# A change to a kernel

A Trainium2 kernel in raw Bass. Each change is traced through the code before it is run; then its result is given, and at the end why.

## The inputs

From the reference program:

~~~python
D_MODEL = 1024
BATCH = 1
SEQ = 128
DEPTH = 2
DEC_BATCH = 1
DEC_SEQ = 512
PAST_LEN = 128
GRID_W = 64
N_MIXERS = 2
N_DA = (DEPTH + 1) // 2
N_ML = DEPTH // 2
DA_HEADS = 8
DA_DK = 64
DA_DV = 2 * DA_DK
DA_QK = DA_HEADS * 2 * DA_DK
DA_V = DA_HEADS * DA_DV
ML_HEADS = 4
ML_DK = D_MODEL // 2 // ML_HEADS
ML_DV = D_MODEL // ML_HEADS
ML_QK = ML_HEADS * ML_DK
ML_V = ML_HEADS * ML_DV
ML_GATES = 2 * 2 * ML_HEADS
ML_IN = 2 * ML_QK + 2 * ML_V + ML_GATES
ML_CHUNK = 64
CONV_W = 3
D_FF = 2816
Q_BLOCK = 128
ROPE_THETA = 10000.0
ALPHA = (2 * DEPTH) ** 0.25
BETA = (8 * DEPTH) ** -0.25
EPS = 1e-5
kernel_name = 'hybrid_diffattn_mlstm_dit_step'
~~~

The reference program's inputs, by name, type and shape:

~~~text
x_prompt: float32 [1, 128, 1024]
x_sample: float32 [1, 512, 1024]
c: float32 [1, 1024]
cache_k: float32 [1, 1, 128, 8, 2, 64]
cache_v: float32 [1, 1, 128, 8, 128]
state_C: float32 [1, 1, 2, 4, 128, 256]
state_n: float32 [1, 1, 2, 4, 128]
state_m: float32 [1, 1, 2, 4]
c_ctx: float32 [1024]
ada_w: float32 [2, 1024, 6144]
ada_b: float32 [2, 6144]
ln_g: float32 [2, 2, 1024]
ln_b: float32 [2, 2, 1024]
da_w_qkv: float32 [1, 1024, 3072]
da_lam: float32 [1, 4, 64]
da_subln: float32 [1, 128]
da_w_o: float32 [1, 1024, 1024]
ml_w_in: float32 [1, 1024, 3088]
ml_conv_w: float32 [1, 3, 1024]
ml_conv_b: float32 [1, 1024]
ml_b_gate: float32 [1, 16]
ml_norm_w: float32 [1, 4, 256]
ml_w_out: float32 [1, 1024, 1024]
ffn_w_up: float32 [2, 1024, 5632]
ffn_conv_w: float32 [2, 3, 5632]
ffn_conv_b: float32 [2, 5632]
ffn_w_down: float32 [2, 2816, 1024]
~~~

## The kernel

This version passes the check below. Parts that the changes do not touch are left out, as marked.

~~~python
import math
from contextlib import ExitStack
import numpy as np
import concourse.bass as bass
from concourse import mybir
F32 = mybir.dt.float32
F32R = mybir.dt.float32r
ALU = mybir.AluOpType
ACT = mybir.ActivationFunctionType
AX = mybir.AxisListType
P = 128
D = 1024
KT = D // P
# ... lines 14 to 16 left out
TP = CTX + LAT
HALF = TP // 2
DFF = 2816
GH = DFF // P // 2
WMAX = GH * P
DA_HEADS, DK = 8, 64
ML_HEADS, MDK, MDV = 4, 128, 256
# ... lines 24 to 47 left out
V_M0 = V_N0 + 2 * ML_HEADS
V_BG = V_M0 + 2 * ML_HEADS
# ... lines 50 to 52 left out
U_QKV = 0
U_WO = U_QKV + 3 * DA_HEADS
U_FFN0 = U_WO + KT
U_MLIN = U_FFN0 + 2 * (2 * GH + KT)
U_MLOUT = U_MLIN + 6 * ML_HEADS
U_FFN1 = U_MLOUT + KT
U_END = U_FFN1 + 2 * (2 * GH + KT)
# ... lines 60 to 65 stand in the diff
ADDS = LAST - 1
PIECES = ((0, 0, L0, 0, 0), (0, L0, HALF, L0, 1), (1, 0, HALF, HALF, 1))
SPANS = ((C0, C0 + CTX, 0), (L0, L0 + LAT, 1))
def _turn_uses():
# ... lines 70 to 83 left out
def _ml_uses():
    order = [("a", 0), ("a", 1), ("g", 0)]
    for h in range(ML_HEADS):
# ... lines 87 to 95 left out
        if h + 1 < ML_HEADS:
            order.append(("a", 2 * h + 2))
    order += [("t", 5 * ML_HEADS - 1), ("c", ML_HEADS - 1), ("s", ML_HEADS - 1)]
    return {u: n for n, u in enumerate(order)}
MUSE = _ml_uses()
def _ml_unit(what, h):
    if what in "qk":
        return (0 if h == 0 else 6 * h - 2) + "qk".index(what)
    o = 4 if h < ML_HEADS - 1 else 2
    return 2 + 6 * h + (int(what[1]) if what[0] == "v" else o + int(what[1]))
ML_ORDER = [at for _, at in sorted((_ml_unit(what, h), 6 * h + c) for h in range(ML_HEADS)
                                   for c, what in enumerate(("q", "k", "v0", "v1", "o0", "o1")))]
GCOL = ((0, 4), (32, 12), (64, 0), (96, 8))
def hybrid_step(nc, a, o):
    ctx = ExitStack()
    with ctx:
# ... lines 112 to 115 left out
        def sem(name):
            return ctx.enter_context(nc.semaphore(name))
        X = sb("X", [P, KT, TP])
        Hh = sb("Hh", [P, KT, TP], F32R)
        Hl = sb("Hl", [P, KT, TP], F32R)
        wraw = [sb(f"wraw{k}", [P, WMAX]) for k in range(2)]
        whi = [sb(f"whi{k}", [P, WMAX], F32R) for k in range(2)]
        wlo = [sb(f"wlo{k}", [P, WMAX], F32R) for k in range(2)]
# ... lines 124 to 133 left out
        nst = sb("nst", [P, 2, ML_HEADS])
# ... lines 135 to 141 left out
        with ExitStack() as s:
# ... lines 143 to 149 left out
            with ExitStack() as g:
                wnh = sb("wnh", [P, D], F32R, g)
                wnl = sb("wnl", [P, D], F32R, g)
# ... lines 153 to 161 left out
        with ExitStack() as s:
            O32 = sb("O32", [P, KT, TP], F32, s)
# ... lines 164 to 181 left out
        with ExitStack() as s:
            O32m = sb("O32m", [P, KT, TP], F32, s)
# ... lines 184 to 199 left out
            c0 = sb("c0", [P, 2, MDV], F32, s)
            cst = c0
            ab = sb("ab", [P, 2, 3 * P], F32, s)
            am = sb("am", [P, 2, 5 * P], F32, s)
            gq = sb("gq", [P, 16, 2, ML_HEADS], F32, s)
# ... lines 205 to 218 left out
            gr = [O32m[0:GR, k, :] for k in range(6)]
# ... lines 220 to 237 left out
            mS = ps("mS", [P, 2, 512], s)
            mT = ps("mT", [P, 2, 512], s)
            mO = ps("mO", [P, 2, 512], s)
        vec_in, const_in, rope_in, ckv_in, swapped = (
# ... lines 242 to 247 stand in the diff
        aw_landed = [sem(f"aw_landed{k}") for k in range(AS)]
        xin = [sem(f"xin{j}") for j in range(KT)]
        fw_landed = [sem(f"fw_landed{k}") for k in range(FS)]
        fw_used, frow_copied, frow_turned = sem("fw_used"), sem("frow_copied"), sem("frow_turned")
        mods_ready = sem("mods_ready")
        mur_ready, side_ready = sem("mur_ready"), sem("side_ready")
        coef_ready, x_scaled = sem("coef_ready"), sem("x_scaled")
        aw_used = sem("aw_used")
        row_copied, row_turned = sem("row_copied"), sem("row_turned")
        cond_ready, cond_padded, ones_ready = sem("cond_ready"), sem("cond_padded"), sem("ones_ready")
        h32_ready, h_hi, h_ready = sem("h32_ready"), sem("h_hi"), sem("h_ready")
        o_ready, x_ready = sem("o_ready"), sem("x_ready")
        sx_ready, mu_done, musq_ready, sq_ready, ss_ready, va_done, var_ready, rstd_ready, rstd_psum, xn_ready = (
            sem(n) for n in ("sx_ready", "mu_done", "musq_ready", "sq_ready", "ss_ready", "va_done", "var_ready", "rstd_ready",
                             "rstd_psum", "xn_ready"))
        conv_ready, silu_ready, prod_ready, g_hi, g_ready = (
            sem(n) for n in ("conv_ready", "silu_ready", "prod_ready", "g_hi", "g_ready"))
        out_done, y_ready = sem("out_done"), sem("y_ready")
        lam_prod, lam_exp = sem("lam_prod"), sem("lam_exp")
        sc_done, nmax_ready, exp_ready, att_ready = (sem(n) for n in ("sc_done", "nmax_ready", "exp_ready", "att_ready"))
        t_full, t_free = sem("t_full"), sem("t_free")
        at_hi = sem("at_hi")
        roped, qk_hi, qk_ready, v_hi = (sem(n) for n in ("roped", "qk_hi", "qk_ready", "v_hi"))
        kv_out = [sem("k_out"), sem("v_out")]
        ck_split, sc_part = sem("ck_split"), sem("sc_part")
        ckc_hi = sem("ckc_hi")
        o_full, o_free, osq_ready, onorm, rms_ready = (
            sem(n) for n in ("o_full", "o_free", "osq_ready", "onorm", "rms_ready"))
        (wg_in, wg_clear, tri_in, wgh_ready, wg_ready, g_done, g_copied, ax_ready, ln_ready, lf_ready, a_ready, gm_ready, gx_ready,
         gq_ready, ab_ready, mt_full, mt_free, ms_done, ma_ready, mk_ready, me_ready, mat_hi, mo_full, mo_free,
         msq_ready, mrstd, mconv, msilu, mq_hi, ml_split, mc_hi, c0_in, c0_split, mv_full, mv_hi, mv_lo, c_out, mout_done, sig_ready) = (
            sem(n) for n in (
# ... lines 280 to 286 left out
        def loop(eng, n, body):
            with eng.Fori(0, n) as i:
                body(i)
        @block.sync
        def _(sp):
            sp.dma_start(vec[:, :], a["vecs"]).then_inc(vec_in, 16)
            sp.dma_start(ident[:, :], a["mats"][:, 0]).then_inc(const_in, 16)
            def load(src, pair, k, width, first=False):
                if not first:
                    sp.wait_ge(w_lo, 2 * pair + k - 1)
                sp.dma_start(wraw[k][:, 0:width], src).then_inc(w_landed[k], 16)
# ... lines 298 to 302 left out
            def load_block(n, first=False):
                for k in range(FS):
                    if not first:
# ... lines 306 to 308 left out
            def load_qkv(v):
                load(a["w_qkv"][v], v // 2, v % 2, D, first=v < 2)
            def load_run(w, base, n, width, at=0):
                def body(i):
                    load_pair(w, base, i, width, at)
                loop(sp, n // 2, body)
            def load_pair(w, base, i, width, at):
                for k in range(2):
                    load(w[bass.ds(2 * i + k + at, 1)].rearrange("a p n -> p (a n)"), base // 2 + i, k, width)
            def swap(n, w):
                sp.wait_ge(pj_copied, 3 * n + w + 1)
# ... lines 320 to 342 left out
            for v in range(6, U_WO + 2):
                load(a["w_qkv"][v] if v < U_WO else a["w_wo"][v - U_WO], v // 2, v % 2, D)
                if v % 3 < 2:
                    swap(v // 3 - 1, v % 3)
            load_run(a["w_wo"], U_WO + 2, KT - 2, D, at=2)
            def load_ffn(layer, base):
                for half in range(2):
                    b = base + half * (2 * GH + KT)
                    at = (2 * layer + half) * 2 * GH
                    if layer:
                        load_run(a["w_up"], b, 2 * GH, D, at=at)
                    else:
                        for i in range(3):
                            load_pair(a["w_up"], b, i, D, at)
                        if half == 0:
                            sp.wait_ge(tile_done, b + 3)
                        load_block(7 * half, first=half == 0)
                        with sp.Fori(3, 9) as i:
                            load_pair(a["w_up"], b, i, D, at)
                            load_block(i + (7 * half - 2))
                        for i in range(9, GH):
                            load_pair(a["w_up"], b, i, D, at)
# ... lines 365 to 368 left out
            for v, at in enumerate(ML_ORDER):
                load(a["w_mlin"][at], (U_MLIN + v) // 2, v % 2, D)
            load_run(a["w_mlout"], U_MLOUT, KT, D)
# ... lines 372 to 381 left out
            sp.wait_ge(c_out, 32 * ML_HEADS)
        @block.gpsimd
        def _(pool):
            nc.gpsimd.memset(ones[:, :], 1.0)
            nc.gpsimd.memset(mean_w[:, :], 1.0 / D).then_inc(ones_ready, 1)
            def split_run(base, n, width):
                def body(i):
                    for k in range(2):
                        pool.wait_ge(w_hi, base + 2 * i + k + 1)
                        nc.gpsimd.tensor_tensor(wlo[k][:, 0:width], wraw[k][:, 0:width],
                                                whi[k][:, 0:width].bitcast(F32), ALU.subtract).then_inc(w_lo, 1)
                loop(pool, n // 2, body)
            def split_ffn(base, n, first):
# ... lines 395 to 402 stand in the diff
                split_run(base + first + KT, 2 * GH - first - KT, D)
# ... lines 404 to 421 stand in the diff
                    add_square(n, j)
            def add_square(n, j):
                pool.wait_ge(sq_ready, KT * n + j + 1)
                if j == 1:
# ... lines 426 to 431 left out
            def h_lo(inst):
                for j in range(KT):
                    pool.wait_ge(h_hi, KT * inst + j + 1)
                    nc.gpsimd.tensor_tensor(Hl[:, j, :], h32[j % 2][:, :], Hh[:, j, :].bitcast(F32), ALU.subtract).then_inc(h_ready, 1)
# ... lines 436 to 438 left out
            def split_one(v, width):
                pool.wait_ge(w_hi, v + 1)
                nc.gpsimd.tensor_tensor(wlo[v % 2][:, 0:width], wraw[v % 2][:, 0:width],
                                        whi[v % 2][:, 0:width].bitcast(F32), ALU.subtract).then_inc(w_lo, 1)
            split_one(0, D)
            split_one(1, D)
            for j in range(KT):
# ... lines 446 to 452 stand in the diff
            split_ffn(U_FFN0, 1, 2)
            split_run(U_MLIN, 2, D)
            h_lo(3)
            for j in range(KT):
# ... lines 457 to 463 stand in the diff
            split_ffn(U_FFN1, 3, 2)
            pool.wait_ge(mur_ready, 1)
            for j in SIDE:
                x = X[:, j, :]
                nc.gpsimd.tensor_tensor(x, x, ss[:, :], ALU.subtract)
                pool.drain()
                if j == SIDE[0]:
                    pool.wait_ge(rstd_ready, 4)
                nc.gpsimd.tensor_tensor(x, x, rs[:, :, :].rearrange("p a b -> p (a b)"), ALU.mult).then_inc(side_ready, 1)
# ... lines 473 to 484 stand in the diff
                        pe.wait_ge(*read)
                for j in ks:
                    wh, wl = (w[:, j * P:(j + 1) * P] for w in spare or (whi[k], wlo[k]))
                    for n in terms:
                        w, x = ((wh, hi), (wl, hi), (wh, lo))[n]
                        for c in range(2):
                            last = mm(out[:, c, 0:HALF], w, x[:, j, c * HALF:(c + 1) * HALF],
# ... lines 492 to 497 stand in the diff
                    pe.wait_ge(h_hi, KT * inst + j + 1)
                    for k in range(2):
                        tile(pair, k, [j], pairs=2, read=reads[k], terms=(0, 1))
                    pe.wait_ge(ready, base + j + 1)
                    for k in range(2):
                        tile(pair, k, [j], pairs=2, terms=(2,))
# ... lines 504 to 528 left out
            def layer_norm_stats(n):
# ... lines 530 to 537 left out
                pe.wait_ge(pj_added, 2 + KT * (RUNS[n] + 1))
# ... lines 539 to 545 left out
            def ffn(layer, base, h_inst):
                for half in range(2):
                    b = base + half * (2 * GH + KT)
                    def up(i, spare=None):
                        for k in range(2):
                            tile(b // 2 + i, k, FULL, pairs=2, read=(pj_copied, copied + 2 * i + k - 1), spare=None if k else spare)
                    copied, added = 3 * DA_HEADS + (2 * layer + half) * 2 * GH + layer * 6 * ML_HEADS, KT * (1 + 2 * layer + half + layer)
                    pe.wait_ge(pj_added, added + 2)
                    if half == 0:
                        first_pair(b // 2, h_ready, KT * h_inst, (0, 2, 3, 5)[h_inst])
                        up(1, (wnh, wnl))
# ... lines 557 to 559 left out
                    if layer:
                        with pe.Fori(2, GH) as i:
# ... lines 562 to 571 left out
                    def down(i):
                        for k in range(2):
                            tile((b + 2 * GH) // 2 + i, k, range(GH), GH, (Gh, Gl), pairs=2, read=(pj_added, added + 2 * i + k + 1))
                    d = (b + 2 * GH) // 2
                    for k, js in ((0, range(GH - 1)), (1, range(4)), (0, (GH - 1,)), (1, range(4, GH))):
                        for j in js:
                            pe.wait_ge(g_ready, GH * (2 * layer + half) + j + 1)
                            tile(d, k, [j], GH, (Gh, Gl), pairs=2, read=(pj_copied, copied + 2 * GH - 1 + k))
                    with pe.Fori(1, KT // 2) as i:
# ... lines 581 to 586 left out
            def qkv(v, ks):
                tile(v // 2, v % 2, ks)
# ... lines 589 to 645 left out
            def turn_v(h):
                pe.wait_ge(pj_copied, 3 * h + 3)
# ... lines 648 to 652 left out
                last.then_inc(t_full, 1)
            def head(h):
                nxt, nxt2, prev, last = h + 1 < DA_HEADS, h + 2 < DA_HEADS, h > 0, h + 1 == DA_HEADS
                q, k, v, q2 = (3 * h + 3 + c for c in range(4))
# ... lines 657 to 663 stand in the diff
                if prev:
                    turn(h - 1, 4)
                if nxt:
                    qkv(k, [0, 1])
# ... lines 668 to 676 left out
                if last:
                    wo([0, 1])
# ... lines 679 to 685 left out
                if last:
                    wo([2, 3])
# ... lines 688 to 693 left out
                if last:
                    wo([4])
                scores(h, 4)
                if nxt2:
# ... lines 698 to 704 stand in the diff
                    rms(h - 1)
                if nxt2:
                    qkv(q2, [4, 5, 6])
            first_pair(0, h_ready, 0, 0)
# ... lines 709 to 723 left out
            def out_unit(k, ks):
                if k:
                    pe.wait_ge(exp_ready, 5 * DA_HEADS)
                for j in ks:
                    pe.wait_ge(h_hi, KT + j + 1)
                    tile(U_WO // 2, k, [j], pairs=2, read=(pj_added, 2), terms=(0, 1))
                    pe.wait_ge(o_ready, j + 1)
                    tile(U_WO // 2, k, [j], pairs=2, terms=(2,))
            out_unit(1, [0])
            turn(DA_HEADS - 1, 4)
            out_unit(1, [1, 2])
            values_lat(DA_HEADS - 1)
            out_unit(1, [3, 4])
# ... lines 737 to 748 stand in the diff
            flatT = mT[:, :, :].rearrange("p a b -> p (a b)")
            flatO = mO[:, :, :].rearrange("p a b -> p (a b)")
            def m_wait(use):
                if MUSE[use] > 0:
                    pe.wait_ge(mt_free, MUSE[use])
            def unit(what, h, ks, terms=(0, 1, 2)):
                v = U_MLIN + _ml_unit(what, h)
                tile(v // 2, v % 2, ks, read=(pj_copied, MCOP + _ml_unit(what, h)), terms=terms)
            def gates(j, terms):
                for n in terms:
                    x, w = ((Hh, wgh), (Hh, wgl), (Hl, wgh))[n]
# ... lines 760 to 763 left out
            def rows(h, d):
                pe.wait_ge(a_ready, 1)
                m_wait(("a", 2 * h + d))
                r = slice(32 * d, 32 * d + ML_HEADS)
                pick_h = ident[r, 32 * d + h:32 * d + h + 1].to_broadcast([ML_HEADS, P])
# ... lines 769 to 797 left out
            def m_turn_v(h, w):
                pe.wait_ge(pj_copied, MCOP + _ml_unit(f"v{w}", h) + 1)
                if w:
                    pe.wait_ge(mv_lo, 2 * h + 1)
                elif h > 0:
# ... lines 803 to 811 left out
            def m_values(h, part):
# ... lines 813 to 819 left out
                for w in range(2):
                    dv = slice(w * P, (w + 1) * P)
                    if part == 0:
                        terms = [(mVh[:, 4, dv], mVl[:, 4, dv], mAph[:, :], mApl[:, :])]
                    else:
                        terms = [(mVh[:, c, dv], mVl[:, c, dv], mAh[:, c, :], mAl[:, c, :]) for c in range(4)]
                        terms += [(mCh[:, d, dv], mCl[:, d, dv], mAh[:, 4 + d, :], mAl[:, 4 + d, :]) for d in range(2)]
                    for c, (vh, vl, th, tl) in enumerate(terms):
                        for n, (v_, t_) in enumerate(((vh, th), (vh, tl), (vl, th))):
                            last = mm(mO[:, w, 0:P if part == 0 else 2 * P], v_, t_, start=(c == 0 and n == 0),
                                      stop=(c == len(terms) - 1 and n == 2))
# ... lines 831 to 849 left out
                        last = mm(mT[:, c, 0:HALF], ones[:, :], sq, start=(w == 0), stop=(w == 1))
                last.then_inc(mt_full, 1)
            def m_head(h):
                prev, last = h > 0, h + 1 == ML_HEADS
# ... lines 854 to 860 stand in the diff
                    unit("v0", h, range(0, 5))
                    rows(h, 1)
                    unit("v0", h, range(5, 8))
                    m_scores(h, 0)
# ... lines 865 to 871 left out
                    early(0, range(0, 3))
                    m_turn_v(h, 0)
                    m_mean(h - 1)
                    early(0, range(3, 8))
                    m_turn_v(h, 1)
                else:
                    unit("v0", h, FULL)
# ... lines 879 to 885 left out
                    early(0, range(0, 2))
                    m_turn_k(h)
                    early(0, range(2, 4))
# ... lines 889 to 891 left out
                    early(0, range(4, 8))
                m_scores(h, 2)
                m_turn(h, 1)
                early(1, range(0, 3))
# ... lines 896 to 898 left out
                early(1, range(3, 5))
                m_states(h)
                early(1, range(5, 8))
                m_scores(h, 3)
                m_turn(h, 2)
                if last:
                    m_values(h, 1)
# ... lines 906 to 912 stand in the diff
                    m_mean(h)
                    out(1, range(2, 6))
                    m_square_sum(h)
                    first_pair(U_MLOUT // 2, o_ready, KT, 4, js=(6, 7))
                else:
# ... lines 918 to 922 left out
                    unit("o1", h, FULL)
                    rows(h + 1, 0)
            pe.wait_ge(wg_ready, 1)
            pe.wait_ge(pj_added, 2 + 3 * KT)
            for j in range(KT):
                pe.wait_ge(h_hi, KT * 3 + j + 1)
# ... lines 929 to 931 left out
                g_last = gates(j, (2,))
                if j == KT - 1:
                    g_last.then_inc(g_done, 1)
                unit("q", 0, [j], (2,))
# ... lines 936 to 942 stand in the diff
        @block.scalar
        def _(act):
            fn = nc.scalar.activation
            def split(pair, k, width=D, guard=True):
                act.wait_ge(w_landed[k], 16 * (pair + 1))
                if guard:
                    act.wait_ge(tile_done, 2 * pair + k - 1)
                nc.scalar.copy(whi[k][:, 0:width], wraw[k][:, 0:width]).then_inc(w_hi, 1)
            def evac(pair, k, dst, pairs=1):
                act.wait_ge(tile_done, 2 * pair + k + 1)
                nc.scalar.copy(dst.rearrange("p (a b) -> p a b", a=2), pj[k if pairs == 2 else 0][:, :, 0:HALF]
                               ).then_inc(pj_copied, 1)
            def h_build(inst, n):
                for j in range(KT):
# ... lines 957 to 962 left out
                    nc.scalar.copy(Hh[:, j, :], h32[j % 2][:, :]).then_inc(h_hi, 1)
            def square(n, j):
                act.wait_ge(pj_added, 2 + KT * RUNS[n] + j + 1)
# ... lines 966 to 968 left out
            def layer_norm(n):
                nc.scalar.preload_act_table_set("natural_log_exp_and_others")
                act.wait_ge(mu_done, n + 1)
                fn(rs[:, :, :], st_mu[:, :, 0:HALF], ACT.Square).then_inc(musq_ready, 1)
                act.wait_ge(var_ready, n + 1)
                fn(rs[:, :, :].rearrange("p a b -> p (a b)"), sx[:, 0:TP], ACT.Ln)
                act.drain()
# ... lines 976 to 984 stand in the diff
                    square(n, j)
            def out_tiles(base, width=D, last_width=D):
                def body(i):
                    for k in range(2):
                        split(base // 2 + i + 1, k, width)
                loop(act, KT // 2 - 1, body)
                if last_width:
                    for k in range(2):
                        split(base // 2 + KT // 2, k, last_width)
            def ffn(layer, base, last=False):
                for half in range(2):
                    b = base + half * (2 * GH + KT)
# ... lines 997 to 1004 stand in the diff
                        if half or not isinstance(i, int) or i > 0:
                            split(b // 2 + i + 1, 0, width)
                        evac(b // 2 + i, 1, fus[1][:, :], pairs=2)
                        split(b // 2 + i + 1, 1, width)
# ... lines 1009 to 1012 left out
                        nc.scalar.copy(g, fpr[:, :]).then_inc(g_hi, 1)
                    body(0)
                    with act.Fori(1, GH - 1) as i:
                        body(i)
                    body(GH - 1, WMAX)
                    b += 2 * GH
                    if half:
                        acc_tiles(b, 2 * layer + 1, WMAX, 0 if last else D)
# ... lines 1021 to 1024 left out
            def build(j):
# ... lines 1026 to 1031 left out
                nc.scalar.copy(Hh[:, j, :], h32[j % 2][:, :]).then_inc(h_hi, 1)
# ... lines 1033 to 1050 left out
            def turned(h, st):
                act.wait_ge(t_full, USE["t", 5 * h + st] + 1)
                if st == 0:
                    nc.scalar.copy(Aph[:, :], psT[:, 0, 0:CTX]).then_inc(at_hi, 1)
                else:
                    i = QT[st]
                    nc.scalar.copy(Ah[:, :, i * P:(i + 1) * P], psT[:, :, :].rearrange("p a b -> p (a b)")[:, 0:5 * P].rearrange(
# ... lines 1058 to 1064 left out
            def copy_kv(n, which, dst):
# ... lines 1066 to 1070 left out
                evac(v // 2, v % 2, dst[:, :], pairs=2 if v == 1 else 1)
# ... lines 1072 to 1074 left out
            def q_hi(n):
                act.wait_ge(roped, 2 * n + 1)
                nc.scalar.copy(Qh[n % 2][:, :], h32[0][:, :]).then_inc(qk_hi, 1)
            def cache_hi(n):
                act.wait_ge(ckv_in, 32 * (n + 1))
                nc.scalar.copy(Kh[n % 2][:, L0 + LAT:KW], ckv[:, 0, :])
                nc.scalar.copy(Vh[n % 2][:, 4, :], ckv[:, 1, :]).then_inc(ckc_hi, 1)
            def k_hi(n):
                act.wait_ge(roped, 2 * n + 2)
                nc.scalar.copy(Kh[n % 2][:, 0:L0 + LAT], h32[1][:, 0:L0 + LAT]).then_inc(qk_hi, 1)
            def values_hi(h):
                act.wait_ge(t_full, USE["v", h] + 1)
                t = psT[:, :, :].rearrange("p a b -> p (a b)")[:, 0:5 * P].rearrange("p (c q) -> p c q", c=5)
                nc.scalar.copy(Vh[h % 2][:, 0:4, :], t[:, 0:4, :])
                nc.scalar.copy(Vh[h % 2][:, 5, :], t[:, 4, :]).then_inc(v_hi, 1)
            def output_hi(src, done, tiles, per=1):
                for j in tiles:
                    act.wait_ge(done, j // per + 1)
                    nc.scalar.copy(Hh[:, j, :], src[:, j, :]).then_inc(h_hi, 1)
            def o_out(h, span, w):
                act.wait_ge(o_full, 2 * h + w + 1)
                nc.scalar.copy(O32[:, h, span[0]:span[1]], psO[:, 0:span[1] - span[0]]).then_inc(o_free, 1)
            def o_square(h):
                act.drain()
                fn(ss[:, :], O32[:, h, :], ACT.Square).then_inc(osq_ready, 1)
# ... lines 1100 to 1104 left out
            def head(h):
# ... lines 1106 to 1114 left out
                else:
                    act.wait_ge(tile_done, 3 * DA_HEADS)
                    output_hi(O32, onorm, (0, 1))
# ... lines 1118 to 1127 left out
                else:
                    output_hi(O32, onorm, (2, 3))
# ... lines 1130 to 1135 left out
                else:
                    output_hi(O32, onorm, (4, 5))
# ... lines 1138 to 1162 left out
            for h in range(DA_HEADS):
                head(h)
            turned(DA_HEADS - 1, 4)
            output_hi(O32, onorm, (DA_HEADS - 2,))
# ... lines 1167 to 1174 stand in the diff
            act.wait_ge(wg_in, 16)
            act.wait_ge(wg_clear, 1)
            for r, c in GCOL:
                last = nc.scalar.copy(wgh[:, :, r:r + 4], wgf[:, :, c:c + 4])
# ... lines 1179 to 1208 left out
            def m_ab(h, d):
                act.wait_ge(mt_full, MUSE["a", 2 * h + d] + 1)
                nc.scalar.copy(ab[:, d, :], flat[:, d * P:d * P + 3 * P]).then_inc(ab_ready, 1)
            def m_turned(h, st):
                i = QT[st]
                act.wait_ge(mt_full, MUSE["t", 5 * h + st] + 1)
                if i == 4:
                    nc.scalar.copy(mAph[:, :], flat[:, 0:P]).then_inc(mat_hi, 1)
                else:
                    c = (i % 2) * P
                    nc.scalar.copy(mAh[:, :, c:c + P], flat[:, 0:6 * P].rearrange("p (c q) -> p c q", c=6)).then_inc(mat_hi, 1)
            def m_out(h, part):
# ... lines 1221 to 1224 left out
                nc.scalar.copy(hO[:, :, at:at + w], mO[:, :, 0:w]).then_inc(mo_free, 1)
# ... lines 1226 to 1228 left out
            def m_q_hi(h):
# ... lines 1230 to 1232 left out
                nc.scalar.copy(mQh[:, :], h32[0][:, :]).then_inc(mq_hi, 1)
            def m_k_hi(h):
                n0 = vec[:, V_N0:V_N0 + 2 * ML_HEADS].rearrange("p (d h) -> p d h", d=2)[:, :, h]
                act.wait_ge(msilu, 2 * h + 2)
                nc.scalar.copy(mKh[:, 0:TP], h32[1][:, :])
                nc.scalar.copy(mKh[:, TP + P:TP + P + 2], n0).then_inc(mq_hi, 1)
            def m_v_hi(h, w):
                act.wait_ge(mv_full, 2 * h + w + 1)
                t = mO[:, :, :].rearrange("p a b -> p (a b)")[:, 0:5 * P].rearrange("p (c q) -> p c q", c=5)
                nc.scalar.copy(vc[:, w * P:(w + 1) * P], t[:, 4, :])
                nc.scalar.copy(mVh[:, :, w * P:(w + 1) * P], t).then_inc(mv_hi, 1)
            def m_load_c(h):
                act.dma_start(c0[:, :, :], a["state_C"][:, h]).then_inc(c0_in, 16)
            def m_c_hi(h):
                act.wait_ge(c0_in, 16 * (h + 1))
                nc.scalar.copy(mCh[:, :, :], c0[:, :, :]).then_inc(mc_hi, 1)
            def m_states(h):
                act.wait_ge(mt_full, MUSE["n", h] + 1)
                act.wait_ge(c0_split, h + 1)
                nc.scalar.copy(nst[:, :, h:h + 1], mT[:, :, MDV:MDV + 1])
                nc.scalar.copy(cst[:, :, :], mT[:, :, 0:MDV]).then_inc(mt_free, 1)
# ... lines 1254 to 1269 left out
            def m_head(h):
                prev, last = h > 0, h + 1 == ML_HEADS
                def early(w):
# ... lines 1273 to 1277 left out
                if prev:
# ... lines 1279 to 1293 left out
                    early(0)
# ... lines 1295 to 1298 left out
                else:
# ... lines 1300 to 1309 left out
                    early(0)
# ... lines 1311 to 1313 left out
                early(1)
                m_turned(h, 2)
                m_out(h, 0)
                if last:
                    act.wait_ge(tile_done, U_MLOUT)
                    output_hi(O32m, mout_done, range(0, 2), per=2)
                    m_exps(h, 4)
                    output_hi(O32m, mout_done, range(2, 4), per=2)
                    m_out(h, 1)
                    output_hi(O32m, mout_done, range(4, 6), per=2)
# ... lines 1324 to 1359 left out
            m_silu(0, 1)
            table()
            m_k_hi(0)
            mevac("v0", 0, hOt[0])
# ... lines 1364 to 1372 stand in the diff
            layer_norm(3)
            for j in ORDER:
                if j in SIDE:
                    act.wait_ge(side_ready, j - SIDE[0] + 1)
# ... lines 1377 to 1380 left out
        def _(dve):
            tt, ts, stt = nc.vector.tensor_tensor, nc.vector.tensor_scalar, nc.vector.scalar_tensor_tensor
# ... lines 1383 to 1405 left out
            def build_lo(j):
                dve.wait_ge(h_hi, j + 1)
                tt(Hl[:, j, :], h32[j % 2][:, :], Hh[:, j, :].bitcast(F32), ALU.subtract).then_inc(h_ready, 1)
# ... lines 1409 to 1411 left out
            def coefficients(ln, shift=None, scale=None):
                at = (2 * ln[0] + ln[1]) * KT
                g, b = vec[:, V_LNG + at:V_LNG + at + KT], vec[:, V_LNB + at:V_LNB + at + KT]
                if shift is None:
                    ts(xa[:, :], g, 1.0, None, ALU.mult)
                    ts(xb[:, :], b, 1.0, None, ALU.mult)
                    dve.drain()
                    return
                ts(xa[:, :], g, ALPHA, None, ALU.mult)
                ts(xb[:, :], b, ALPHA, None, ALU.mult)
                ts(la[:, :, :], scale, 1.0, None, ALU.add)
# ... lines 1423 to 1428 left out
            def gated(base, gate, acc):
# ... lines 1430 to 1432 left out
                def tile(j, k):
                    dve.wait_ge(tile_done, base + j + 1)
                    for bank, c0, c1, at, m in PIECES:
                        x = X[:, bass.ds(j, 1), at:at + c1 - c0].rearrange("p a t -> p (a t)")
                        gt = mods[:, bass.ds(gate + j, 1), m]
                        last = stt(out=x, in0=pj[k][:, bank, c0:c1], scalar=gt, in1=x, op0=ALU.mult, op1=ALU.add)
                    last.then_inc(pj_added, 1)
                if not acc:
                    def body(i):
# ... lines 1442 to 1444 left out
                    loop(dve, KT // 2, body)
# ... lines 1446 to 1452 left out
            def layer_norm(n):
# ... lines 1454 to 1458 left out
                ts(sx[:, 0:TP], sx[:, 0:TP], 0.0, EPS, ALU.max, ALU.add).then_inc(var_ready, 1)
# ... lines 1460 to 1462 left out
                for j in range(tiles + LEAD):
# ... lines 1464 to 1468 left out
                    if j < tiles:
                        x = X[:, j, :].rearrange("p (a b) -> p a b", a=2)
                        tt(x, x, st_mu[:, :, 0:HALF], ALU.subtract)
                    if j > 0:
                        dve.drain()
            def conv(c, f, tap, bias):
                ts(c[:, :], f[:, :], tap[1], bias, ALU.mult, ALU.add)
                dve.drain()
                for t0, t1 in ((C0, L0), (L0, TP)):
                    stt(out=c[:, t0 + 1:t1], in0=f[:, t0:t1 - 1], scalar=tap[0], in1=c[:, t0 + 1:t1], op0=ALU.mult, op1=ALU.add)
                dve.drain()
                for t0, t1 in ((C0, L0), (L0, TP)):
# ... lines 1481 to 1486 stand in the diff
                    w0 = V_FCW + (2 * layer + half) * 3 * 2 * GH
                    b0 = V_FCB + (2 * layer + half) * 2 * GH
                    copied = 3 * DA_HEADS + layer * 6 * ML_HEADS + 2 * cnt
                    def body(i):
                        for k in range(2):
                            f, c = fus[k], fcv[k]
                            dve.wait_ge(pj_copied, copied + 2 * i + k + 1)
# ... lines 1494 to 1501 left out
                        tt(gl, fpr[:, :], gh.bitcast(F32), ALU.subtract).then_inc(g_ready, 1)
                    if layer:
                        loop(dve, GH, body)
                    else:
                        if half == 0:
                            pad_cond(condf)
                        loop(dve, 9, body)
                        copy_block(half)
                        with dve.Fori(9, GH) as i:
                            body(i)
# ... lines 1512 to 1521 left out
            nc.vector.memset(xa[:, :], 0.0).then_inc(pj_added, 1)
            nc.vector.memset(xb[:, :], 0.0).then_inc(pj_added, 1)
# ... lines 1524 to 1532 left out
            ts(la[:, :, :], mod(0, 1), 1.0, None, ALU.add)
            ts(lb[:, :, :], mod(0, 0), 1.0, None, ALU.mult).then_inc(coef_ready, 1)
# ... lines 1535 to 1541 left out
            ts(lam[:, 6:7], vec[:, V_SUB:V_SUB + 1], 1.0 - LAM_INIT, None, ALU.mult)
            dve.wait_ge(lam_exp, 1)
            stt(out=lam[:, 4:5], in0=lam[:, 3:4], scalar=-LAM_INIT, in1=lam[:, 2:3], op0=ALU.add, op1=ALU.subtract)
            dve.drain()
            def nmax(h, st):
# ... lines 1547 to 1551 left out
                ts(sm[:, 2:4], sm[:, 0:2], -QSCALE, None, ALU.mult).then_inc(nmax_ready, 1)
            def combine(h, st):
# ... lines 1554 to 1560 left out
                ts(p_[:, 0, 0:w], p_[:, 0, 0:w], sm[:, 6:7], None, ALU.mult)
# ... lines 1562 to 1564 left out
            def turned(h, st):
                dve.wait_ge(at_hi, 5 * h + st + 1)
                if st == 0:
                    tt(Apl[:, :], psT[:, 0, 0:CTX], Aph[:, :].bitcast(F32), ALU.subtract).then_inc(t_free, 1)
                else:
                    i = QT[st]
                    t = psT[:, :, :].rearrange("p a b -> p (a b)")[:, 0:5 * P].rearrange("p (c q) -> p c q", c=5)
                    tt(Al[:, :, i * P:(i + 1) * P], t, Ah[:, :, i * P:(i + 1) * P].bitcast(F32), ALU.subtract).then_inc(t_free, 1)
# ... lines 1573 to 1581 left out
            def q_lo(n):
                dve.wait_ge(qk_hi, 2 * n + 1)
                tt(Ql[n % 2][:, :], h32[0][:, :], Qh[n % 2][:, :].bitcast(F32), ALU.subtract).then_inc(qk_ready, 1)
            def k_lo(n):
                par = n % 2
                dve.wait_ge(ckc_hi, n + 1)
                tt(Kl[par][:, L0 + LAT:KW], ckv[:, 0, :], Kh[par][:, L0 + LAT:KW].bitcast(F32), ALU.subtract)
                tt(Vl[par][:, 4, :], ckv[:, 1, :], Vh[par][:, 4, :].bitcast(F32), ALU.subtract).then_inc(ck_split, 1)
                dve.wait_ge(qk_hi, 2 * n + 2)
                tt(Kl[par][:, 0:L0 + LAT], h32[1][:, 0:L0 + LAT], Kh[par][:, 0:L0 + LAT].bitcast(F32),
                   ALU.subtract).then_inc(qk_ready, 1)
            def values_lo(n):
# ... lines 1594 to 1596 left out
                tt(Vl[par][:, 0:4, :], t[:, 0:4, :], Vh[par][:, 0:4, :].bitcast(F32), ALU.subtract)
                tt(Vl[par][:, 5, :], t[:, 4, :], Vh[par][:, 5, :].bitcast(F32), ALU.subtract).then_inc(t_free, 1)
            def normalise(h):
                dve.wait_ge(rms_ready, h + 1)
                stt(out=O32[:, h, :], in0=O32[:, h, :], scalar=lam[:, 6:7], in1=rs[:, :, :].rearrange("p a b -> p (a b)"),
# ... lines 1602 to 1648 left out
            gated(U_WO, 2 * KT, True)
# ... lines 1650 to 1653 left out
            def gate_columns():
# ... lines 1655 to 1662 left out
                for d in range(2):
                    r, c = 32 * d, V_M0 + ML_HEADS * d
# ... lines 1665 to 1670 left out
            ts(wgh[:, :, :], wgl[:, :, :].bitcast(F32), 0.0, None, ALU.mult).then_inc(wg_clear, 1)
            gate_columns()
            dve.wait_ge(wgh_ready, 1)
            for r, c in GCOL:
                last = tt(wgl[:, :, r:r + 4], wgf[:, :, c:c + 4], wgh[:, :, r:r + 4].bitcast(F32), ALU.subtract)
# ... lines 1676 to 1680 left out
            ts(mKh[:, TP:TP + P], ident[:, :], 1.0, None, ALU.mult)
            ts(mKl[:, TP:TP + P], ident[:, :], 0.0, None, ALU.mult)
# ... lines 1683 to 1687 left out
            def gate_rows():
# ... lines 1689 to 1692 left out
                stt(out=gr[0], in0=gr[0], scalar=0.0, in1=gr[2], op0=ALU.min, op1=ALU.subtract)
# ... lines 1694 to 1696 left out
                ts(b, gr[0], 1.0, None, ALU.mult)
# ... lines 1698 to 1701 left out
                for span, rev in ((lat, lat_rev), (ctx_, ctx_rev)):
                    scan(O32m[back, 2, rev], ones[back, 0:1].to_broadcast([4, span.stop - span.start]), O32m[back, 0, rev], 0.0,
                         ALU.mult, ALU.add)
                dve.drain()
                tt(Ar[0:GR, :], gr[1], b, ALU.subtract).then_inc(a_ready, 1)
# ... lines 1707 to 1709 left out
                ts(mx, Ar[0:GR, :], 1.0, None, ALU.mult)
# ... lines 1711 to 1714 left out
                scan(O32m[back, 3, lat_rev], Ar[back, lat_rev], Ar[back, lat_rev], gm0[back, :], ALU.max, ALU.max)
                scan(O32m[back, 3, ctx_rev], Ar[back, ctx_rev], Ar[back, ctx_rev], 0.0, ALU.max, ALU.max)
                dve.drain()
                tt(gr[5], mx, b, ALU.add)
                for d, c in ((0, C0 + CTX - 1), (1, C0)):
                    r = slice(32 * d, 32 * d + 4)
                    ts(gnb[r, :], O32m[r, 3, c:c + 1], -1.0, math.log(KSCALE), ALU.mult, ALU.add)
                    last = tt(mst[r, :], O32m[r, 3, c:c + 1], O32m[r, 2, c:c + 1], ALU.add)
                last.then_inc(gm_ready, 1)
                dve.drain()
            def gate_tables():
                dve.wait_ge(mt_full, MUSE["g", 0] + 1)
                t = flat.rearrange("p (s d c) -> p s d c", s=16, d=2)
                nc.vector.tensor_copy(gq[:, :, :, :], t[:, :, :, 0:ML_HEADS]).then_inc(mt_free, 1)
                dve.drain()
                ts(gq[:, 0:5, :, :], gq[:, 0:5, :, :], -1.0, None, ALU.mult).then_inc(gq_ready, 1)
# ... lines 1731 to 1738 left out
            def m_combine(h, st):
# ... lines 1740 to 1763 left out
                if i < 4:
                    tt(mdn[:, 8:10], mdn[:, 6:8], e0, ALU.mult)
                    dve.drain()
                    for d in range(2):
                        ts(mA[:, (4 + d) * P:(5 + d) * P], mS[:, 1, 0:P], mdn[:, 8 + d:9 + d], None, ALU.mult)
                    if i < 3:
                        ts(mA[:, (i + 1) * P:LAT], mW[:, 1, (i + 1) * P:LAT], mdn[:, 7:8], None, ALU.mult)
                d0 = 0 if i == 4 else i * P
                ts(mA[:, 0:d0 + P], mW[:, 0, 0:d0 + P], mdn[:, 6:7], None, ALU.mult)
# ... lines 1773 to 1775 left out
            def m_turned(h, st):
                i = QT[st]
                dve.wait_ge(mat_hi, 5 * h + st + 1)
                if i == 4:
                    tt(mApl[:, :], flat[:, 0:P], mAph[:, :].bitcast(F32), ALU.subtract).then_inc(mt_free, 1)
                else:
                    c = (i % 2) * P
                    tt(mAl[:, :, c:c + P], flat[:, 0:6 * P].rearrange("p (c q) -> p c q", c=6),
                       mAh[:, :, c:c + P].bitcast(F32), ALU.subtract).then_inc(mt_free, 1)
            def m_conv(h, w):
                dve.wait_ge(pj_copied, MCOP + _ml_unit("qk"[w], h) + 1)
                if h > 1:
                    dve.wait_ge(mv_full, 2 * (h - 1) + w + 1)
                elif h == 1 and w == 1:
# ... lines 1790 to 1793 left out
            def m_q_lo(h):
                dve.wait_ge(mq_hi, 2 * h + 1)
                tt(mQl[:, :], h32[0][:, :], mQh[:, :].bitcast(F32), ALU.subtract)
            def m_k_lo(h):
                n0 = vec[:, V_N0:V_N0 + 2 * ML_HEADS].rearrange("p (d h) -> p d h", d=2)[:, :, h]
                dve.wait_ge(mq_hi, 2 * h + 2)
                tt(mKl[:, TP + P:TP + P + 2], n0, mKh[:, TP + P:TP + P + 2].bitcast(F32), ALU.subtract)
                tt(mKl[:, 0:TP], h32[1][:, :], mKh[:, 0:TP].bitcast(F32), ALU.subtract).then_inc(mk_ready, 1)
            def m_v_lo(h, w):
                dve.wait_ge(mv_hi, 2 * h + w + 1)
                t = mO[:, :, :].rearrange("p a b -> p (a b)")[:, 0:5 * P].rearrange("p (c q) -> p c q", c=5)
                tt(mVl[:, :, w * P:(w + 1) * P], t, mVh[:, :, w * P:(w + 1) * P].bitcast(F32), ALU.subtract).then_inc(mv_lo, 1)
            def m_c_lo(h):
                dve.wait_ge(mc_hi, h + 1)
                tt(mCl[:, :, :], c0[:, :, :], mCh[:, :, :].bitcast(F32), ALU.subtract).then_inc(c0_split, 1)
# ... lines 1809 to 1880 left out
            dve.wait_ge(c_out, 32 * ML_HEADS)
# ... lines 1882 to 1961 left out
~~~

## The check

Each version is built for the chip and then run in the instruction-level simulator with its race detector on. The run must end, and the outputs must be finite and agree with the reference within bounds. A version can fail by a data race, a semaphore race, a deadlock, NaN or inf, wrong values, a read of memory that it has not written, or a refusal by the build. The simulator fills memory that was never written with NaN and refuses most reads of bytes that still belong to an earlier tile. The race detector takes semaphore waits and drains, with what follows from them, as order. Queue order serves between TensorE's matmuls and transposes, except in the row-tile case below; on another engine it does not order a compute instruction's write after an earlier compute instruction's read, whatever the distance. It also counts as data races, when nothing orders them, two engines on one PSUM bank and 32-partition quadrant, reads included; two matmuls from different row tiles of one tiling mode into one bank and quadrant; and two Pool instructions in which different Q7 cores both read or both write the same 16 partitions, the cores being counted from each operand's start partition. A wait on an engine's compute instruction covers its earlier compute instructions. Most reads of SBUF or PSUM bytes last written under another tensor's name are refused, padding included.

## Change 1, to the kernel above

~~~diff
--- before.py
+++ after.py
@@ -60,6 +60,7 @@
 MCOP = 3 * DA_HEADS + 4 * GH
 RUNS = (0, 2, 3, 5)
 LAST = KT - 1
+CUT = 6
 LEAD = 2
 ORDER = (0, 1, 5, 2, 3, 6, 4, 7)
 SIDE = (5, 6, 7)
@@ -242,6 +243,7 @@
             sem(n) for n in ("vec_in", "const_in", "rope_in", "ckv_in", "swapped"))
         w_landed = [sem(f"w_landed{k}") for k in range(2)]
         w_hi, w_lo = sem("w_hi"), sem("w_lo")
+        part_used, part_hi, part_lo = sem("part_used"), sem("part_hi"), sem("part_lo")
         tile_done = sem("tile_done")
         pj_copied = sem("pj_copied")
         pj_added = sem("pj_added")
@@ -395,8 +397,7 @@
                 b = base + 2 * GH + KT
                 for j in range(KT):
                     if j == 0:
-                        pool.wait_ge(w_hi, base + first + 1)
-                        nc.gpsimd.tensor_tensor(wnl[:, :], wraw[0][:, 0:D], wnh[:, :].bitcast(F32), ALU.subtract).then_inc(w_lo, 1)
+                        pool.wait_ge(w_lo, base + first + 1)
                     else:
                         split_one(base + first + j, D)
                     residual(j)
@@ -404,18 +405,25 @@
                 split_run(base + 2 * GH, KT, WMAX)
                 split_run(b, 2 * GH, D)
                 out_split(b + 2 * GH, n, WMAX, 0)
-            def output_lo(src, h_inst):
+            def output_lo(src, h_inst, n, early):
                 def body(j):
                     pool.wait_ge(h_hi, KT * h_inst + j + 1)
                     lo, x, hi = (t[:, bass.ds(j, 1), :].rearrange("p a t -> p (a t)") for t in (Hl, src, Hh))
                     nc.gpsimd.tensor_tensor(lo, x, hi.bitcast(F32), ALU.subtract).then_inc(o_ready, 1)
-                loop(pool, KT, body)
+                loop(pool, early, body)
+                pool.wait_ge(part_hi, n + 1)
+                nc.gpsimd.tensor_tensor(wlo[0][:, 0:CUT * P], wraw[0][:, 0:CUT * P], whi[0][:, 0:CUT * P].bitcast(F32),
+                                        ALU.subtract).then_inc(part_lo, 1)
+                for j in range(early, KT):
+                    pool.wait_ge(h_hi, KT * h_inst + j + 1)
+                    nc.gpsimd.tensor_tensor(Hl[:, j, :], src[:, j, :], Hh[:, j, :].bitcast(F32), ALU.subtract).then_inc(o_ready, 1)
             def out_split(base, n, width, first):
                 for i in range(first, KT):
                     k = i % 2
+                    c0 = CUT * P if i == first == 2 else 0
                     pool.wait_ge(w_hi, base + i + 1)
-                    nc.gpsimd.tensor_tensor(wlo[k][:, 0:width], wraw[k][:, 0:width],
-                                            whi[k][:, 0:width].bitcast(F32), ALU.subtract).then_inc(w_lo, 1)
+                    nc.gpsimd.tensor_tensor(wlo[k][:, c0:width], wraw[k][:, c0:width],
+                                            whi[k][:, c0:width].bitcast(F32), ALU.subtract).then_inc(w_lo, 1)
                     if i >= 3:
                         add_square(n, i - 2)
                 for j in range(KT - 2, LAST):
@@ -446,7 +454,7 @@
                 pool.wait_ge(h_hi, j + 1)
                 nc.gpsimd.tensor_scalar(X[:, j, :], X[:, j, :], ALPHA, None, ALU.mult).then_inc(x_scaled, 1)
             split_run(U_QKV + 2, 3 * DA_HEADS, D)
-            output_lo(O32, 1)
+            output_lo(O32, 1, 0, KT - 1)
             out_split(U_WO, 0, D, 2)
             split_run(U_FFN0, 2, D)
             h_lo(2)
@@ -457,7 +465,7 @@
                 split_one(U_MLIN + 2 + j, D)
                 residual(j)
             split_run(U_MLIN + 2 + KT, 6 * ML_HEADS - KT, D)
-            output_lo(O32m, 4)
+            output_lo(O32m, 4, 1, CUT)
             out_split(U_MLOUT, 2, D, 2)
             split_run(U_FFN1, 2, D)
             h_lo(5)
@@ -473,12 +481,15 @@
         @block.tensor
         def _(pe):
             mm = nc.tensor.matmul
-            def tile(pair, k, ks, n_k=KT, src=None, pairs=1, read=None, spare=None, terms=(0, 1, 2)):
+            def tile(pair, k, ks, n_k=KT, src=None, pairs=1, read=None, spare=None, terms=(0, 1, 2), weights=None):
                 v = 2 * pair + k
                 hi, lo = src or (Hh, Hl)
                 out = pj[k if pairs == 2 else 0]
+                if weights:
+                    pe.wait_ge(*weights)
+                elif ks[0] == 0 and terms[0] == 0:
+                    pe.wait_ge(w_lo, v + 1)
                 if ks[0] == 0 and terms[0] == 0:
-                    pe.wait_ge(w_lo, v + 1)
                     if read is None and (not isinstance(v, int) or v > 0):
                         read = (pj_copied, v)
                     if read:
@@ -492,6 +503,7 @@
                                       start=(j == 0 and n == 0), stop=(j == n_k - 1 and n == 2))
                 if ks[-1] == n_k - 1 and terms[-1] == 2:
                     last.then_inc(tile_done, 1)
+                return last
             FULL = range(KT)
             def first_pair(pair, ready, base, inst, js=FULL, reads=((), ())):
                 for j in js:
@@ -657,7 +669,8 @@
                 def wo(ks):
                     for j in ks:
                         pe.wait_ge(o_ready, j + 1)
-                        tile(U_WO // 2, 0, [j], pairs=2)
+                        done = tile(U_WO // 2, 0, [j], pairs=2)
+                    return done
                 scores(h, 0)
                 if nxt:
                     qkv(q, [7])
@@ -698,7 +711,7 @@
                     qkv(q2, [0])
                 turn(h, 3)
                 if last:
-                    wo([5])
+                    wo([5]).then_inc(part_used, 1)
                 if nxt2:
                     qkv(q2, [1, 2, 3])
                 if prev:
@@ -737,12 +750,16 @@
             rms(DA_HEADS - 1)
             out_unit(0, [6])
             out_unit(1, [5, 6])
-            def project_rest(base, added):
-                with pe.Fori(1, KT // 2) as i:
+            def project_rest(base, n, added):
+                v = base // 2 + 1
+                tile(v, 0, range(CUT), pairs=2, read=(pj_added, added + 3), weights=(part_lo, n + 1))
+                tile(v, 0, range(CUT, KT), pairs=2, weights=(w_lo, base + 3))
+                tile(v, 1, FULL, pairs=2, read=(pj_added, added + 4))
+                with pe.Fori(2, KT // 2) as i:
                     for k in range(2):
                         tile(base // 2 + i, k, FULL, pairs=2, read=(pj_added, added + 2 * i + k + 1))
             first_pair(U_WO // 2, o_ready, 0, 1, js=(7,))
-            project_rest(U_WO, 0)
+            project_rest(U_WO, 0, 0)
             layer_norm_stats(0)
             ffn(0, U_FFN0, 1)
             layer_norm_stats(1)
@@ -854,7 +871,8 @@
                 def out(k, ks):
                     for j in ks:
                         pe.wait_ge(o_ready, KT + j + 1)
-                        tile(U_MLOUT // 2, k, [j], pairs=2, read=(pj_copied, MCOP + 6 * ML_HEADS))
+                        done = tile(U_MLOUT // 2, k, [j], pairs=2, read=(pj_copied, MCOP + 6 * ML_HEADS))
+                    return done
                 def early(w, ks):
                     unit(f"o{w}" if last else "qk"[w], h if last else h + 1, ks)
                 if prev:
@@ -906,7 +924,7 @@
                     out(0, range(0, 2))
                     m_scores(h, 4)
                     m_turn(h, 3)
-                    out(0, range(2, 6))
+                    out(0, range(2, CUT)).then_inc(part_used, 1)
                     m_turn(h, 4)
                     out(1, range(0, 2))
                     m_values(h, 2)
@@ -936,7 +954,7 @@
             unit("k", 0, FULL)
             for h in range(ML_HEADS):
                 m_head(h)
-            project_rest(U_MLOUT, 3 * KT)
+            project_rest(U_MLOUT, 1, 3 * KT)
             layer_norm_stats(2)
             ffn(1, U_FFN1, 3)
             layer_norm_stats(3)
@@ -976,9 +994,16 @@
                 fn(rs[:, :, :], rs[:, :, :], ACT.Exp, scale=-0.5).then_inc(rstd_ready, 1)
                 act.drain()
                 nc.scalar.copy(st_va[:, :, 0:HALF], rs[:, :, :]).then_inc(rstd_psum, 1)
-            def acc_tiles(base, n, width, last_width):
+            def part_split(base, n):
+                act.wait_ge(w_landed[0], 16 * (base // 2 + 2))
+                act.wait_ge(part_used, n + 1)
+                nc.scalar.copy(whi[0][:, 0:CUT * P], wraw[0][:, 0:CUT * P]).then_inc(part_hi, 1)
+            def acc_tiles(base, n, width, last_width, parted=False):
                 for j in range(KT):
-                    if j < KT - 2:
+                    if parted and j == 0:
+                        act.wait_ge(tile_done, base + 1)
+                        nc.scalar.copy(whi[0][:, CUT * P:D], wraw[0][:, CUT * P:D]).then_inc(w_hi, 1)
+                    elif j < KT - 2:
                         split(base // 2 + j // 2 + 1, j % 2, width)
                     elif last_width:
                         split(base // 2 + KT // 2, j % 2, last_width)
@@ -997,8 +1022,7 @@
                     cnt = (2 * layer + half) * GH
                     def body(i, width=D):
                         if half == 0 and isinstance(i, int) and i == 0:
-                            act.wait_ge(w_landed[0], 16 * (b // 2 + 2))
-                            nc.scalar.copy(wnh[:, :], wraw[0][:, 0:D]).then_inc(w_hi, 1)
+                            act.wait_ge(w_hi, b + 3)
                         if not isinstance(i, int) or cnt + i > 0:
                             act.wait_ge(conv_ready, 2 * cnt + 2 * i)
                         evac(b // 2 + i, 0, fus[0][:, :], pairs=2)
@@ -1167,8 +1191,9 @@
             o_out(DA_HEADS - 1, (L0, L0 + LAT), 1)
             o_square(DA_HEADS - 1)
             rms(DA_HEADS - 1)
+            part_split(U_WO, 0)
             output_hi(O32, onorm, (KT - 1,))
-            acc_tiles(U_WO, 0, D, D)
+            acc_tiles(U_WO, 0, D, D, parted=True)
             layer_norm(0)
             h_build(2, 0)
             ffn(0, U_FFN0, last=False)
@@ -1364,9 +1389,10 @@
             gate_exps()
             for h in range(ML_HEADS):
                 m_head(h)
+            part_split(U_MLOUT, 1)
             output_hi(O32m, mout_done, range(6, 8), per=2)
             act.wait_ge(c_out, 32 * ML_HEADS)
-            acc_tiles(U_MLOUT, 2, D, D)
+            acc_tiles(U_MLOUT, 2, D, D, parted=True)
             layer_norm(2)
             h_build(5, 2)
             ffn(1, U_FFN1, last=True)
@@ -1481,6 +1507,11 @@
                     last = stt(out=c[:, t0:t1 - 1], in0=f[:, t0 + 1:t1], scalar=tap[2], in1=c[:, t0:t1 - 1], op0=ALU.mult, op1=ALU.add)
                 return last
             def ffn(layer, base):
+                for k in range(2):
+                    dve.wait_ge(w_landed[k], 16 * (base // 2 + 2))
+                ts(wnh[:, :], wraw[0][:, 0:D], 1.0, None, ALU.mult).then_inc(w_hi, 1)
+                dve.drain()
+                tt(wnl[:, :], wraw[0][:, 0:D], wnh[:, :].bitcast(F32), ALU.subtract).then_inc(w_lo, 1)
                 for half in range(2):
                     b = base + half * (2 * GH + KT)
                     cnt = (2 * layer + half) * GH
~~~

### Trace

1. Hunks in order.
- Constant `CUT = 6`; columns 0:768 of a 1024-wide weight tile.
- Semaphores `part_used`, `part_hi`, `part_lo`.
- Pool `split_ffn`: the `wnl` split becomes `wait_ge(w_lo, base + first + 1)`.
- Pool `output_lo`: loop of `early` tiles, then a partial `wlo[0]` split, then the remaining `Hl` tiles. `out_split`: `c0 = 768` at i = 2.
- The calls `output_lo(O32, 1, 0, 7)` and `output_lo(O32m, 4, 1, 6)`.
- PE `tile`: `weights` argument and return value. `wo` and `out` return the last matmul and increment `part_used`. `project_rest` peels i = 1.
- ACT `part_split`; `acc_tiles(parted=True)`; ACT `ffn` waits on `w_hi` instead of writing `wnh`.
- DVE `ffn` writes `wnh` and `wnl` and increments `w_hi` and `w_lo`.

2. Numbers. GH = 11, U_WO = 24, U_FFN0 = 32, U_MLIN = 32 + 60 = 92, U_MLOUT = 116, U_FFN1 = 124. All but GH are even. Tile v owns `w_hi` value v+1 and `w_lo` value v+1.

3. Early half of tile 26 (k = 0). `part_split(24, 0)` waits `w_landed[0] >= 16*14 = 224`, the load of pair 13, which is tile 26. That load waited `w_lo >= 25`, so Pool had finished reading `wraw[0]` and `whi[0]` for tile 24. Does PE still read `whi[0][:, 0:768]` for tile 24? `wo` takes j = 0..5 in order and `wo([5]).then_inc(part_used, 1)` marks the last of its matmuls. The Trainium skill on TensorE says matmuls complete in program order, so all six column blocks are read. The j = 6 and j = 7 matmuls read 768:1024 only, which the copy leaves alone.

4. Does that matmul take two increments? `tile` adds `tile_done` only when `ks[-1] == n_k - 1`; 5 is not 7. In layer 1, `range(2, CUT)` ends with j = 5 as well. One increment each.

5. Pool part. It waits `part_hi >= n+1`, then writes `wlo[0][:, 0:768]`. PE's reads of the old `wlo[0]` there came before `part_used`, hence before `part_hi`. For `wraw[0]`, the load of tile 28 waits `w_lo >= 27`, which Pool raises in `out_split` at i = 2, after both subtractions; the completion wait covers the earlier one. The ACT reads of `wraw[0]` precede `w_hi` 27, which Pool waited for.

6. Late half. ACT at j == 0 waits `tile_done >= 25`, the same value that `split(13, 0)` used (2*13 - 1). It copies 768:1024 and raises `w_hi` to 27. The landing wait was already made by `part_split` on ACT. `c0 = CUT * P if i == first == 2` selects 768 only at i = 2 of the calls with first = 2; the calls with first = 0 keep c0 = 0. Columns 0:768 and 768:1024 together cover the tile in both `whi[0]` and `wlo[0]`.

7. PE consumption. `tile(13, 0, range(6), read=(pj_added, added+3), weights=(part_lo, 1))`: the old loop at i = 1, k = 0 gave added + 2 + 0 + 1, the same. Start is set only at j = 0, n = 0. The second call waits `w_lo >= 27`, continues with j = 6, 7, stops at j = 7, n = 2 and raises `tile_done`. Its ks[0] = 6 skips the read wait, which was already taken. `tile(13, 1, ...)` waits `w_lo >= 28` and `pj_added` added + 4, as before. The loop resumes at i = 2. The next write of `whi[0]`, tile 28, waits `tile_done >= 27`, so both parts have been read.

8. Can the parts deadlock in layer 0? PE's j = 5 needs `o_ready` 6, from Pool's seven-tile loop; `part_used` follows. ACT reaches `part_split` after `rms(7)`. Pool's loop also supplies `o_ready` 7 for `out_unit(0, [6])`; its `h_hi` comes from `output_hi(..., (DA_HEADS - 2,))`, before `part_split`. Then Pool waits `part_hi`, which ACT gives before `output_hi` of tile 7. PE's j = 7 follows. Tile 26's load needs only `w_lo` 25, already raised by `split_run(U_QKV + 2, 24)`. No cycle.

9. Layer 1. Pool's loop covers j = 0..5, whose `h_hi` arrives inside ACT's last `m_head`. PE's `out(0, range(2, 6))` needs `o_ready` up to 14, all from that loop, and raises `part_used` to 2. ACT's `part_split(116, 1)` stands before `output_hi(..., range(6, 8))`; it waits 16*60 on `w_landed[0]`, pair 59, tile 118. PE's `first_pair(..., js=(6, 7))` comes after `part_used`. No cycle.

10. Now `w_hi` and `w_lo` each have a second incrementing engine. Can DVE's increment be counted in place of an earlier one? DVE waits both `w_landed[k] >= 16*(16+2) = 288`, so tiles 34 and 35 have landed. Tile 35's load waited `w_lo >= 34`, which Pool raises after `w_hi` 34. So DVE always provides `w_hi` 35 and `w_lo` 35. After it, ACT waits `w_hi >= b+3 = 35` and only then splits tile 35 (`w_hi` 36); Pool waits `w_lo >= 35` before `split_one(35)`. Both sides are ordered, so the semaphore-race suspicion closes on the k = 1 landing wait. In layer 1, 124//2 + 2 = 64 gives tiles 126 and 127 likewise, with `w_lo` 126 before and 127 from DVE.

11. The new pair `wnh`, `wnl`. `ts` writes `wnh` from SBUF, `dve.drain()` covers the read-after-write hazard the Trainium skill on VectorE describes, and `tt` writes `wnl` and raises `w_lo`. PE's `up(1, (wnh, wnl))` waits `w_lo >= 35` for tile 34, covering both writes. The next load into `wraw[0]`, tile 36, waits `w_lo >= 35`. Both operands are SBUF at partition 0, F32 in and F32R out, with the same dtypes as the printed `ts(mKh...)` and `tt` forms. Multiplication by 1.0 keeps the value before rounding.

12. Memory reuse under `wnh`. It belongs to a scope that closes before the attention scopes open, so it may share bytes with attention or mLSTM buffers. DVE's landing waits follow `w_lo` 34 and `w_hi` 34, hence ACT and Pool work up to then, and the output projection completed by PE behind them. In layer 1 ACT waits `c_out` before `acc_tiles`, and that reaches DVE by the same chain; DVE also has its own `c_out` wait. The block loads in layer 0 wait `tile_done >= b + 3`, tile 34, after `wnh` was read. Exact addresses and lines 1066 to 1070 are left out, so nothing further can be claimed.

13. Can DVE stall at the new waits? Tile 35's load comes before `sp.wait_ge(tile_done, b + 3)` in SP's order (i = 0, 1, 2 first) and needs Pool's `split_run(U_FFN0, 2, D)`, itself dependent on ACT's j = 6, 7 of `acc_tiles`. Those need the DVE accumulation and PE output tiles, which precede DVE's `ffn`, and the loads of SP and the splits and square sums of Pool for the output projection. Pool reaches its `w_lo` wait after `h_lo(2)`, which does not need DVE's split. PE's tiles 32 and 33 use `whi`/`wlo`. ACT waits for `w_hi` 35 before any `evac` of layer half 0, and DVE needs no such evac first.

14. Weighing. No failing step was found. Riskiest are DVE's `w_hi`/`w_lo` increments; `dve.wait_ge(w_landed[k], 16 * (base // 2 + 2))` for k = 1 orders them. The partial overwrite of `whi[0]` is closed by `act.wait_ge(part_used, n + 1)`. The residual risk lies in left-out lines and scope layout. The forecast is a pass.

Verdict before the run: it passes the check (chance of passing: 86 in 100).

### Result

The version passed the check. It also gave the right result on a Trainium2 chip.

## Why change 1 passed

A near version failed with a semaphore race:

~~~text
SemaphoreRace: DVE (I-13589) increments semaphore 108:w_lo from 34 to 35 and is not ordered after SP (I-379)'s wait for it >= 34, which can be met by Pool (I-958) (incremented it to 34) and also by this update: on hardware the wait may pass after either.
~~~

From that version to this one:

~~~diff
--- before.py
+++ after.py
@@ -1508,5 +1508,6 @@
                 return last
             def ffn(layer, base):
-                dve.wait_ge(w_landed[0], 16 * (base // 2 + 2))
+                for k in range(2):
+                    dve.wait_ge(w_landed[k], 16 * (base // 2 + 2))
                 ts(wnh[:, :], wraw[0][:, 0:D], 1.0, None, ALU.mult).then_inc(w_hi, 1)
                 dve.drain()
~~~

The riskiest edit gives `w_hi` and `w_lo` a second incrementing engine. DVE's `ffn` raises `w_lo` for tile 34, while SP's `load` for tile 35 waits `w_lo >= 2 * pair + k - 1` = 2*17 + 1 - 1 = 34.

The near version waits only on `w_landed[0]`. That proves tile 34 landed, whose load needed `w_lo >= 33`. Nothing then orders DVE's increment after SP's wait for 34. The message names exactly this: SP's wait may be met by Pool's increment to 34 and also by DVE's. On such a schedule DVE's could supply 34 before Pool finishes tile 33, so `wraw[1]` could be overwritten while still being read (not run).

The passing version loops `for k in range(2)` over `dve.wait_ge(w_landed[k], 16 * (base // 2 + 2))`. For k = 1, 288 means tile 35 has landed, so SP has passed its wait and Pool has already raised `w_lo` to 34. DVE's increment is then always the 35th.

The deciding rule, that an increment must not be able to meet a wait meant for an earlier increment, comes from the message. The ordering comes from the code.

The partial overwrite of `whi[0]` is held by `act.wait_ge(part_used, n + 1)`, backed by the Trainium skill on TensorE: matmuls complete in program order.

The trace in hindsight. The forecast was right. Step 10 decided it: it derived 288, the wait for 34 in tile 35's load, and named the k = 1 landing wait as what closes the semaphore race, which is what the near run shows.



The recount agrees for 224 and 25 in step 3, 27 in steps 5 to 7, 16*60 and 14 in step 9, and 126 and 127 in step 10. Step 12 rests partly on left-out lines: the scope layout and the chain said to order the earlier users of the bytes under `wnh`. The simulator pass settles that doubt for the checker, as well as the deadlock doubts of steps 8, 9 and 13; the right result on the chip is separate evidence.

To carry over. When an engine newly increments a shared counting semaphore, list every wait on it below the new value and find the line that orders the increment after that wait or after the increments meant to meet it. For a DMA issuer's wait, a landing wait on the DMA issued behind it supplies that order; one on an earlier DMA does not.
